# A change to a kernel

A Trainium2 kernel in raw Bass for eight cores. Each change is traced through the code before it is run; then its result is given, and at the end why.

## The inputs

From the reference program:

~~~python
D_MODEL = 1024
BATCH = 8
SEQ = 2048
DEPTH = 1
DEC_BATCH = 128
DEC_SEQ = 4
PAST_LEN = 16384
PAGE_SIZE = 128
D_MIX = D_MODEL
D_POOL = D_MIX // 2
D_CONV = D_MIX - D_POOL
POOL_WINDOWS = (2, 4, 8, 16)
N_POOL_GROUPS = len(POOL_WINDOWS)
POOL_GC = D_POOL // N_POOL_GROUPS
POOL_BUF = max(POOL_WINDOWS) - 1
N_CONV_HEADS = 8
CONV_HEAD_DIM = D_CONV // N_CONV_HEADS
CONV_W = 3
D_FF = 2816
D_IN_PROJ = D_POOL + 3 * D_CONV
RMS_EPS = 1e-6
kernel_name = 'hybrid_pool_shortconv_convffn_step'
def setup_inputs(seed: int = 0) -> dict:
    key = jax.random.key(seed)
    ks = jax.random.split(key, 24)
    f32 = jnp.float32
    nrm = lambda k, s, sc: jax.random.normal(k, s, f32) * sc
    return {
        'x_prompt': nrm(ks[0], (BATCH, SEQ, D_MODEL), 1.0),
        'x_sample': nrm(ks[1], (DEC_BATCH, DEC_SEQ, D_MODEL), 1.0),
        'state_pool': nrm(ks[2], (DEPTH, DEC_BATCH, POOL_BUF, D_POOL), 1.0),
        'state_conv': nrm(ks[3], (DEPTH, DEC_BATCH, CONV_W - 1, D_CONV), 1.0),
        'state_ffn': nrm(ks[4], (DEPTH, DEC_BATCH, CONV_W - 1, 2 * D_FF), 1.0),
        'c_prompt': nrm(ks[5], (BATCH, D_MODEL), 1.0),
        'c_sample': nrm(ks[6], (DEC_BATCH, D_MODEL), 1.0),
        'w_ada': nrm(ks[7], (DEPTH, D_MODEL, 6 * D_MODEL), 0.02),
        'b_ada': nrm(ks[8], (DEPTH, 6 * D_MODEL), 0.02),
        'g_pre_mix': 1.0 + nrm(ks[9], (DEPTH, D_MODEL), 0.05),
        'g_post_mix': 1.0 + nrm(ks[10], (DEPTH, D_MODEL), 0.05),
        'g_pre_ffn': 1.0 + nrm(ks[11], (DEPTH, D_MODEL), 0.05),
        'g_post_ffn': 1.0 + nrm(ks[12], (DEPTH, D_MODEL), 0.05),
        'w_in': nrm(ks[13], (DEPTH, D_MODEL, D_IN_PROJ), D_MODEL ** -0.5),
        'pool_w': nrm(ks[14], (DEPTH, N_POOL_GROUPS, POOL_GC, POOL_GC), POOL_GC ** -0.5),
        'pool_scale': 1.0 + nrm(ks[15], (DEPTH, D_POOL), 0.1),
        'conv_w': nrm(ks[16], (DEPTH, CONV_W, D_CONV), CONV_W ** -0.5),
        'w_out': nrm(ks[17], (DEPTH, D_MIX, D_MODEL), D_MIX ** -0.5),
        'ffn_w_up': nrm(ks[18], (DEPTH, D_MODEL, 2 * D_FF), D_MODEL ** -0.5),
        'ffn_conv_w': nrm(ks[19], (DEPTH, CONV_W, 2 * D_FF), CONV_W ** -0.5),
        'ffn_w_down': nrm(ks[20], (DEPTH, D_FF, D_MODEL), D_FF ** -0.5),
    }
~~~

## The kernel

This version passes the check below. Parts that the changes do not touch are left out, as marked.

~~~python
import numpy as np
from contextlib import ExitStack
import concourse.bass as bass
import concourse.mybir as mybir
from concourse.bass_utils import run_bass_kernel_spmd
F32 = mybir.dt.float32
BF16 = mybir.dt.bfloat16
AF = mybir.ActivationFunctionType
ALU = mybir.AluOpType
NCORES = 8
D = 1024
KC = 8
T = 2048
NS = 16
DS = 4
TS = NS * DS
# ... lines 17 to 22 left out
PB = 15
NV = 196
V_GPRE = 0
V_GFFN = 8
V_BADA = 16
# ... lines 28 to 33 left out
class Region:
# ... lines 35 to 39 left out
    def alias(self, olds):
        for o in olds:
            if o.w is not None:
                self.r.append(o.w)
            self.r.extend(o.r)
# ... lines 45 to 49 left out
class Op:
    __slots__ = ("eng", "fn", "deps", "order", "sig", "need", "dma", "sem", "n", "idx", "cost", "nbytes", "start", "fin")
def _free(ap):
    n = 1
    for s in ap.shape[1:]:
        n *= s
    return n
class Gauge:
    def __init__(self, eng):
        self.eng = eng
        self.us = 0.0
        self.nbytes = 0
    def matmul(self, out, lhsT, rhs, start=True, stop=True):
        n = _free(rhs)
        self.us += max(0.06, 0.00042 * n) if n > 64 else 0.05
# ... lines 65 to 71 stand in the diff
            self.us += 0.1 + 0.0023 * n
        else:
            self.us += base + rate * n
    def tensor_tensor(self, out, a, b, op):
        self._vec(out, 0.15, 0.00105)
    def scalar_tensor_tensor(self, out, a, s, b, op0, op1):
        self._vec(out, 0.21, 0.00105)
    def tensor_scalar(self, out, a, s1, s2, op0, op1=None):
        self._vec(out, 0.17, 0.0006)
# ... lines 81 to 86 left out
    def dma_start(self, out=None, in_=None):
        self.us += 0.9 if self.eng == "pool" else 0.06
# ... lines 89 to 92 left out
class Sched:
# ... lines 94 to 99 left out
    def _mk(self, eng, fn, reads, writes, deps):
# ... lines 101 to 106 left out
        o.sem = None
# ... lines 108 to 127 left out
        o.deps = d
# ... lines 129 to 135 left out
    def op(self, eng, fn, reads=(), writes=(), deps=()):
        return self._mk(eng, fn, reads, writes, deps)
    def dma(self, eng, fn, sem, n, reads=(), writes=(), deps=()):
        o = self._mk(eng, fn, reads, writes, deps)
        o.dma = True
        o.sem = sem
        o.n = n
        sem.count += 16 * n
        o.sig = (sem, sem.count)
        if sem in self.last_sem:
            o.order.add(self.last_sem[sem])
        self.last_sem[sem] = o
# ... lines 148 to 213 left out
    def emit(self, eng, e):
        waited = {}
        for o in self.ops[eng]:
# ... lines 217 to 221 left out
            for s, v in need.items():
                if waited.get(s, 0) < v:
# ... lines 224 to 228 left out
            if o.dma:
                assert len(r) == o.n, (len(r), o.n)
                for i in r:
                    i.then_inc(o.sem.h, 16)
# ... lines 233 to 239 left out
def mm_group(out_ap, lhs_list, rhs_list):
    def fn(e):
        n = len(lhs_list)
        inst = None
        for i in range(n):
            inst = e.matmul(out_ap, lhs_list[i], rhs_list[i], start=(i == 0), stop=(i == n - 1))
        return inst
    return fn
# ... lines 248 to 262 left out
def build_program():
# ... lines 264 to 274 left out
    wada_d = din("w_ada", [D, 6 * D])
    win_d = din("w_in", [D, 2048])
    pw_d = din("pool_w", [512, 128])
    wout_d = din("w_out", [D, D])
# ... lines 279 to 291 left out
    arena = es.enter_context(nc.sbuf_tensor("arena", [128, ARENA_BYTES // 2], BF16))
    cur = [0]
    def alloc(shape, dtype):
        esz = 4 if dtype == F32 else 2
        n = 1
        for s in shape[1:]:
            n *= s
        off = cur[0]
        cur[0] += (n * esz + 31) // 32 * 32
        assert cur[0] <= ARENA_BYTES, ("SBUF arena overflow", cur[0])
        ap = arena[:, off // 2: off // 2 + n * esz // 2]
        if dtype == F32:
            ap = ap.bitcast(F32)
        if len(shape) == 3:
            ap = ap.rearrange("p (a b) -> p a b", b=shape[2])
        elif len(shape) == 4:
            ap = ap.rearrange("p (a b c) -> p a b c", b=shape[2], c=shape[3])
        if shape[0] < 128:
            ap = ap[0:shape[0]]
        return ap
# ... lines 312 to 316 left out
    G1T = alloc([128, KC, 17], F32)
    S1T = alloc([128, KC, 17], F32)
    G2T = alloc([128, KC, 17], F32)
    S2T = alloc([128, KC, 17], F32)
# ... lines 321 to 327 left out
    RING_N = 4
    RING = [alloc([128, KC, 256], BF16) for _ in range(RING_N)]
# ... lines 330 to 339 left out
    ROWB1 = alloc([128, D], F32)
    ROWG1 = alloc([128, D], F32)
# ... lines 342 to 344 left out
    WIN_ = alloc([128, KC, 2048], BF16)
    x_off = cur[0]
    HB = [alloc([128, KC, 512], BF16) for _ in range(2)]
    HS = alloc([128, KC, TS], BF16)
    POOLW = alloc([128, 4, 128], BF16)
    VW = 528
    VB = [alloc([128, VW], F32) for _ in range(4)]
    TT_ = [alloc([128, VW], F32) for _ in range(2)]
    SBW = NS * (PB + DS)
    TP = [alloc([128, SBW], F32) for _ in range(2)]
    QB = [alloc([128, 514], F32) for _ in range(4)]
    XC = alloc([128, 512], F32)
    ACC = alloc([128, 512], F32)
    DB = [alloc([128, 512], BF16) for _ in range(2)]
    VS = alloc([128, 4, NS, PB + DS], F32)
    QS = alloc([128, 4, NS, 2 + DS], F32)
    SMPP = alloc([128, 4, TS + PB], F32)
# ... lines 362 to 368 stand in the diff
    cur[0] = xn1_off
    ROWB2 = alloc([128, D], F32)
    ROWG2 = alloc([128, D], F32)
    assert cur[0] <= x_end
    cur[0] = x_end
    WOUT = alloc([128, KC, D], BF16)
    BY = [alloc([128, KC, 512], BF16) for _ in range(2)]
    BYS = alloc([128, KC, TS], BF16)
    GT1P = alloc([128, D], F32)
    GT1S = alloc([128, D], F32)
    XN2 = [alloc([128, D], BF16) for _ in range(4)]
    p1_end = cur[0]
    XNS = QB[0].bitcast(BF16)[:, 0:D]
    G2COLS = 1024 + TS
    cur[0] = win_off
    H2B = alloc([128, KC, G2COLS], BF16)
    GTP = alloc([128, D], F32)
    GTS = alloc([128, D], F32)
    USB = [alloc([128, 4, NS, 6], F32) for _ in range(2)]
    TSB = [alloc([128, 4, TS], F32) for _ in range(2)]
# ... lines 389 to 391 left out
    TB2 = [alloc([128, 1024], F32) for _ in range(2 * NT2)]
# ... lines 393 to 398 left out
    PS = es.enter_context(nc.psum_tensor("ps", [128, 8, 512], F32))
# ... lines 400 to 404 left out
    K = Sched()
    R = Region
    r_ps = [R("ps%d" % i) for i in range(8)]
    r_ring = [R("ring%d" % i) for i in range(RING_N)]
    s_ring = [new_sem("ring%d" % i) for i in range(RING_N)]
# ... lines 410 to 414 left out
    r_vecs, r_vd, r_sc, r_rep, r_id, r_idb, r_invc, r_eps = [R(n) for n in
                                                             ("vecs", "vd", "sc", "rep", "id", "idb", "invc", "eps")]
    r_g1, r_s1, r_g2, r_s2 = R("g1"), R("s1"), R("g2"), R("s2")
    r_gt1, r_gt = R("gt1"), R("gt")
# ... lines 419 to 425 left out
    def release_xt(i):
        assert i not in xt_free
        xt_free.append(i)
# ... lines 429 to 431 left out
    def finish():
        K.op("sp", None, deps=out_ops)
        K.finalize(esems)
        with nc.Block() as block:
            @block.tensor
            def _(e):
                K.emit("pe", e)
            @block.scalar
            def _(e):
                K.emit("act", e)
            @block.vector
            def _(e):
                K.emit("dve", e)
            @block.gpsimd
            def _(e):
                K.emit("pool", e)
            @block.sync
            def _(e):
                K.emit("sp", e)
        es.close()
        return nc
# ... lines 453 to 462 stand in the diff
    ST_SS1, ST_RS1, ST_SSM, ST_RSM, ST_SS2, ST_RS2, ST_SSF, ST_RSF = range(8)
    r_stat = [[R("stat%d_%d" % (k, t)) for t in range(17)] for k in range(8)]
    def rms_act(src_ap, rows, k_ss, k_rs, t, src_regs, junk, r_junk):
        K.op("act", lambda e: e.activation(out=junk, in_=src_ap, func=AF.Square, accum_out=STAT[0:rows, k_ss, t:t + 1]),
             reads=src_regs, writes=[r_stat[k_ss][t], r_junk])
        K.op("act", lambda e: e.activation(out=STAT[0:rows, k_rs, t:t + 1], in_=STAT[0:rows, k_ss, t:t + 1],
                                           func=AF.Sqrt, bias=EPSB[0:rows, :], scale=1.0 / D),
# ... lines 470 to 473 left out
    def load_x(t, src_d, reads=(), deps=()):
        r0, rows = tile_rows(t)
        xi = next_xt()
        dma1("sp", XT[xi][0:rows, :], src_d[r0:r0 + rows, :], reads=reads, writes=[r_xt[xi]], sem=s_xt[xi], deps=deps)
        return xi
    dma1("sp", CTS, cT_d.rearrange("(kc p) s -> p kc s", p=128), writes=[r_sc])
    dma1("sp", IDF, ident_d, writes=[r_id])
    dma1("sp", VECS, vecs_d, writes=[r_vecs])
    r_poolw = R("poolw")
    r_win = [R("win%d" % i) for i in range(5)]
    r_wout = [R("wout%d" % i) for i in range(2)]
    r_xn1 = [R("xn1_%d" % i) for i in range(4)]
    r_xn2 = [R("xn2_%d" % i) for i in range(4)]
    r_xns = R("xns")
    xload = {}
    def h_load(t, deps=()):
        xload[t] = load_x(t, x_d, deps=deps)
    def h_buf(t):
        return (XN2[0], r_xn2[0]) if t == 16 else (XN1[t % 4], r_xn1[t % 4])
    def h_act(t):
        r0, rows = tile_rows(t)
        xi = xload[t]
        xn, r_xn = h_buf(t)
        rms_act(XT[xi][0:rows, :], rows, ST_SS1, ST_RS1, t, [r_xt[xi]], xn[0:rows, :], r_xn)
    def h_dve(t):
        r0, rows = tile_rows(t)
        xi = xload.pop(t)
        xn, r_xn = h_buf(t)
        rms_recip(rows, ST_RS1, t)
        K.op("dve", lambda e: e.tensor_scalar(xn[0:rows, :], XT[xi][0:rows, :], STAT[0:rows, ST_RS1, t:t + 1], None, ALU.mult),
             reads=[r_xt[xi], r_stat[ST_RS1][t]], writes=[r_xn])
        release_xt(xi)
# ... lines 506 to 513 stand in the diff
    def _invc(e):
        inst = None
        for g, w in enumerate(WIN):
            for t in range(w - 1):
# ... lines 518 to 523 left out
    def _vd(e):
        e.tensor_scalar(VD[:, 0:8], VECS[:, V_BADA + 8:V_BADA + 16], 1.0, None, ALU.add)
        return e.tensor_scalar(VD[:, 8:16], VECS[:, V_BADA + 24:V_BADA + 32], 1.0, None, ALU.add)
    K.op("dve", _vd, reads=[r_vecs], writes=[r_vd])
    def _rep(e):
        e.tensor_copy(REP[:, :, 0:128], SC[:, :, 0:1].to_broadcast([128, KC, 128]))
        return e.tensor_copy(REP[:, :, 128:192].rearrange("p k (s r) -> p k s r", r=DS),
                             SC[:, :, 1:17].unsqueeze(3).to_broadcast([128, KC, NS, DS]))
    K.op("dve", _rep, reads=[r_sc], writes=[r_rep])
    r_vb = [R("vb%d" % i) for i in range(4)]
# ... lines 534 to 540 stand in the diff
    r_smpp = [R("smpp%d" % i) for i in range(4)]
    r_smpt = [R("smpt%d" % i) for i in range(4)]
    r_smp2 = [R("smp2%d" % i) for i in range(4)]
    r_smp2t = [R("smp2t%d" % i) for i in range(4)]
    r_stg = [R("stg%d" % i) for i in range(3)]
    r_rows1, r_rows2 = R("rows1"), R("rows2")
    r_hb = [[R("hb%d_%d" % (i, k)) for k in range(4)] for i in range(2)]
    r_hs = R("hs")
    r_by = [[R("by%d_%d" % (c, k)) for k in range(KC)] for c in range(4)]
    r_bys = [R("bys%d" % k) for k in range(KC)]
    dma1("sp", STG0[0:120, :], stp_d[0:120, :], writes=[r_stg[0]])
    dma1("sp", STG1[0:120, :], stp_d[120:240, :], writes=[r_stg[1]])
    dma1("sp", STG2[0:32, :], stc_d, writes=[r_stg[2]])
# ... lines 554 to 563 left out
    dma1("pool", POOLW, pw_d.rearrange("(g c) d -> c g d", c=128), writes=[r_poolw])
# ... lines 565 to 574 left out
    def h_ev(gi, bank, eng, GT, ST, r_mod, dst, c0, r_dst):
        def f(e):
            inst = None
            for kk in range(2):
                kc = 2 * gi + kk
# ... lines 580 to 585 left out
        K.op(eng, f, reads=[r_ps[bank]] + r_mod, writes=[r_dst])
    def samp_tr_ev(bank, xn, r_xn, GT, ST, r_mod, dst, c0, r_dst):
        K.op("pe", tr_group([psb(bank)[:, kc * 128:kc * 128 + TS] for kc in range(KC)],
                            [xn[0:TS, kc * 128:(kc + 1) * 128] for kc in range(KC)], IDB[0:TS, 0:TS]),
             reads=[r_xn, r_idb], writes=[r_ps[bank]])
        src = psb(bank).rearrange("p (k n) -> p k n", k=KC)[:, :, 0:TS].rearrange("p k (s r) -> p k s r", r=DS)
        o_ = dst[:, :, c0:c0 + TS].rearrange("p k (s r) -> p k s r", r=DS)
        chain(K, "dve", [lambda e: e.tensor_tensor(o_, src, GT[:, :, 1:17].unsqueeze(3).to_broadcast([128, KC, NS, DS]), ALU.mult),
                         lambda e: e.tensor_tensor(o_, o_, ST[:, :, 1:17].unsqueeze(3).to_broadcast([128, KC, NS, DS]), ALU.add)],
              [r_ps[bank]] + r_mod, [r_dst])
    def h_T(c, gi, bank, eng):
        h_tr(gi, bank, XN1, r_xn1)
        h_ev(gi, bank, eng, G1T, S1T, [r_g1, r_s1], HB[c % 2], 0, r_hb[c % 2][gi])
    def ada_piece(vec, p, bank, dst, r_dst, bcol, gcol):
        i = ada.pop((vec, p))
        def f(e):
            inst = None
            for q in range(2):
                for kc in range(KC):
                    inst = e.matmul(PS[:, bank, q * 18:(q + 1) * 18], RING[i][:, kc, q * 128:(q + 1) * 128], SC[:, kc, :],
                                    start=(kc == 0), stop=(kc == KC - 1))
            return inst
        K.op("pe", f, reads=[r_ring[i], r_sc], writes=[r_ps[bank]])
        src = PS[:, bank, 0:36].rearrange("p (q s) -> p q s", q=2)[:, :, 0:17]
        d = dst[:, 2 * p:2 * p + 2, :]
        b = (VD if gcol is not None else VECS)[:, bcol + 2 * p:bcol + 2 * p + 2].unsqueeze(2).to_broadcast([128, 2, 17])
        fns = [lambda e: e.tensor_tensor(d, src, b, ALU.add)]
        if gcol is not None:
            g_ = VECS[:, gcol + 2 * p:gcol + 2 * p + 2].unsqueeze(2).to_broadcast([128, 2, 17])
            fns.append(lambda e: e.tensor_tensor(d, d, g_, ALU.mult))
        chain(K, "dve", fns, [r_ps[bank], r_vd, r_vecs], [r_dst])
    def gate_piece(vec, p, bank, rowb, rowg, r_rows, dstP, dstS, r_dst):
        i = ada.pop((vec, p))
        sl = slice(p * 256, (p + 1) * 256)
        def f(e):
            inst = None
            for (M, m0, n0) in ((128, 0, 0), (TS, 128, 256)):
                for kc in range(KC):
                    inst = e.matmul(PS[0:M, bank, n0:n0 + 256], REP[:, kc, m0:m0 + M], RING[i][:, kc, :],
                                    start=(kc == 0), stop=(kc == KC - 1))
            return inst
        K.op("pe", f, reads=[r_ring[i], r_rep], writes=[r_ps[bank]])
        for (M, n0, dst) in ((128, 0, dstP), (TS, 256, dstS)):
            chain(K, "dve", [lambda e, M=M, n0=n0, dst=dst: e.tensor_tensor(dst[0:M, sl], PS[0:M, bank, n0:n0 + 256], rowb[0:M, sl], ALU.add),
                             lambda e, M=M, dst=dst: e.tensor_tensor(dst[0:M, sl], dst[0:M, sl], rowg[0:M, sl], ALU.mult)],
                  [r_ps[bank], r_rows], [r_dst])
    for h, (stg, rg) in enumerate(((STG0, r_stg[0]), (STG1, r_stg[1]))):
        K.op("pe", tr_group([PS[:, 2 + h, g * 120:(g + 1) * 120] for g in range(4)],
                            [stg[0:120, g * 128:(g + 1) * 128] for g in range(4)], IDF[0:120, 0:120]),
             reads=[rg, r_id], writes=[r_ps[2 + h]])
        K.op("act", lambda e, h=h: e.activation(
            out=VS[:, :, h * 8:(h + 1) * 8, 0:PB],
            in_=PS[:, 2 + h, 0:480].rearrange("p (g s r) -> p g s r", g=4, r=PB), func=AF.Copy),
            reads=[r_ps[2 + h]], writes=r_vs)
    K.op("pe", tr_group([PS[:, 3, j * 32:(j + 1) * 32] for j in range(4)],
                        [STG2[0:32, j * 128:(j + 1) * 128] for j in range(4)], IDF[0:32, 0:32]),
         reads=[r_stg[2], r_id], writes=[r_ps[3]])
    K.op("act", lambda e: e.activation(
        out=QS[:, :, :, 0:2], in_=PS[:, 3, 0:128].rearrange("p (j s r) -> p j s r", j=4, r=2), func=AF.Copy),
        reads=[r_ps[3]], writes=r_qs)
    start_banks = [6, 7, 0, 1]
    for gi in range(4):
        h_tr(gi, start_banks[gi], XN1, r_xn1)
    for p in range(4):
        ada_piece(1, p, 4 + p % 2, G1T, r_g1, 0, V_GPRE)
        ada_load(0, p)
    last = None
    for p in range(4):
        ada_piece(0, p, 4 + p % 2, S1T, r_s1, V_BADA, None)
    dma1("pool", WIN_[:, :, 0:512], win_d[:, 0:512].rearrange("(kc p) n -> p kc n", p=128), writes=[r_win[0]])
# ... lines 656 to 669 stand in the diff
            for (o_, l_, r_, st, sp_) in jobs:
# ... lines 671 to 689 stand in the diff
        cur_lo = 16
        scur = 0
        for lev in range(g + 1, 0, -1):
            sh = 1 << (lev - 1)
            bounds.append((sh, max(cur_lo, sh)))
            cur_lo = max(cur_lo - sh, 0)
        bounds.reverse()
        srcb, rsrc = V, rV
        for n_, (sh, lo_) in enumerate(bounds):
            dstb, rdst = TT_[n_ % 2], r_tt[n_ % 2]
            K.op("dve", lambda e, dstb=dstb, srcb=srcb, lo_=lo_, sh=sh: e.tensor_tensor(
                dstb[:, lo_:528], srcb[:, lo_:528], srcb[:, lo_ - sh:528 - sh], ALU.add), reads=[rsrc], writes=[rdst])
            srcb, rsrc = dstb, rdst
        Sw, rSw = srcb, rsrc
        Dt, rD = DB[g % 2], r_db[g % 2]
        fns = [lambda e: e.scalar_tensor_tensor(Dt, Sw[:, 16:528], 1.0 / w, V[:, 16:528], ALU.mult, ALU.subtract)]
        if c == 0:
            fns.append(lambda e: e.tensor_tensor(Sw[:, 16:32], Sw[:, 16:32], INVC[:, g, :], ALU.mult))
            fns.append(lambda e: e.tensor_tensor(Dt[:, 0:16], Sw[:, 16:32], V[:, 16:32], ALU.subtract))
        chain(K, "dve", fns, [rSw, rV, r_invc], [rD, rSw])
        if c < 3:
            K.op("pool", lambda e: e.tensor_copy(V[:, 1:16], V[:, 513:528]), reads=[], writes=[rV])
        else:
            K.op("pool", lambda e: e.tensor_copy(SMPP[:, g, TS:TS + PB], V[:, 513:528]), reads=[rV], writes=[r_smpt[g]])
# ... lines 714 to 775 stand in the diff
            K.op("pool", lambda e: e.tensor_copy(Q[:, 0:2], Q[:, 512:514]), reads=[], writes=[rQ])
# ... lines 777 to 787 stand in the diff
    r_yd = [R("yd%d" % t) for t in range(17)]
    def O_load(t):
        oload[t] = load_x(t, x_d)
    def post_b1(t, b, xi, k_ss, k_rs, GTt, r_gtt, final):
        r0, rows = tile_rows(t)
        psv = PS[0:rows, b:b + 2, :].rearrange("p a n -> p (a n)")
        rms_act(psv, rows, k_ss, k_rs, t, [r_ps[b], r_ps[b + 1]], TMP[0:rows, :], r_tmp)
        rms_recip(rows, k_rs, t)
# ... lines 796 to 802 stand in the diff
    def O_mm(t, b):
        r0, rows = tile_rows(t)
        if t == 16:
            lhs = [BYS[:, kc, :] for kc in range(KC)]
            rr = r_bys
        else:
            lhs = [BY[(t // 4) % 2][:, kc, (t % 4) * 128:(t % 4 + 1) * 128] for kc in range(KC)]
            rr = r_by[t // 4]
        for hb in range(2):
            K.op("pe", mm_group(PS[0:rows, b + hb, :], lhs, [WOUT[:, kc, hb * 512:(hb + 1) * 512] for kc in range(KC)]),
                 reads=rr + [r_wout[hb]], writes=[r_ps[b + hb]])
        GTt = GT1S if t == 16 else GT1P
        post_b1(t, b, oload[t], ST_SSM, ST_RSM, GTt, r_gt1, False)
    def b2_buf(t):
        return (XNS, r_xns) if t == 16 else (XN2[t % 4], r_xn2[t % 4])
    def b2_act(t):
        r0, rows = tile_rows(t)
        xi = oload[t]
        xn, r_xn = b2_buf(t)
        rms_act(XT[xi][0:rows, :], rows, ST_SS2, ST_RS2, t, [r_xt[xi]], xn[0:rows, :], r_xn)
    def b2_dve(t):
        r0, rows = tile_rows(t)
        xi = oload.pop(t)
        xn, r_xn = b2_buf(t)
        rms_recip(rows, ST_RS2, t)
        K.op("dve", lambda e: e.tensor_scalar(xn[0:rows, :], XT[xi][0:rows, :], STAT[0:rows, ST_RS2, t:t + 1], None, ALU.mult),
             reads=[r_xt[xi], r_stat[ST_RS2][t]], writes=[r_xn])
        release_xt(xi)
    r_h2 = [[R("h2_%d_%d" % (c, k)) for k in range(4)] for c in range(4)]
    r_h2s = R("h2s")
    def h2_T(c, gi, bank, eng):
        h_tr(gi, bank, XN2, r_xn2)
        dst, c0 = (H2A if c < 2 else H2B), (c % 2) * 512
# ... lines 836 to 927 stand in the diff
    r_xns.alias(r_qb[0:1] + r_qb[1:2])
    K.dma("sp", lambda e: [e.dma_start(out=ROWB2, in_=rows_d[2:3, :].to_broadcast([128, D])),
                           e.dma_start(out=ROWG2, in_=rows_d[3:4, :].to_broadcast([128, D]))], next_misc(), 2, writes=[r_rows2])
    gate2 = [lambda p=p: gate_piece(5, p, 4, ROWB2, ROWG2, r_rows2, GTP, GTS, r_gt) for p in range(4)]
    ffn_wi = {}
    def ffn_load(gi, i):
        if i < NPAIR and (gi, i) not in ffn_wi:
            ffn_wi[(gi, i)] = ring_load(wup_d[:, i * 256:(i + 1) * 256])
    def state_out():
        K.op("pe", tr_group([PS[0:TS + PB, 5, g * 128:(g + 1) * 128] for g in range(4)],
                            [SMPP[:, g, :] for g in range(4)], IDF), reads=r_smpp + r_smpt + [r_id], writes=[r_ps[5]])
        K.op("act", lambda e: e.activation(out=TT_[0][0:TS + PB, 0:512], in_=PS[0:TS + PB, 5, :], func=AF.Copy),
             reads=[r_ps[5]], writes=[r_tt[0]])
        K.op("pe", tr_group([PS[0:34, 5, j * 128:(j + 1) * 128] for j in range(4)],
                            [SMP2[:, j, :] for j in range(4)], IDF), reads=r_smp2 + r_smp2t + [r_id], writes=[r_ps[5]])
        K.op("act", lambda e: e.activation(out=TT_[1][0:34, 0:512], in_=PS[0:34, 5, :], func=AF.Copy),
             reads=[r_ps[5]], writes=[r_tt[1]])
        out_ops.append(K.dma("sp", lambda e: [e.dma_start(out=nps_d[s, PB - DS:PB, :], in_=TT_[0][s * DS:(s + 1) * DS, 0:512])
                                              for s in range(NS)] + [e.dma_start(out=npp_d, in_=TT_[0][TS:TS + PB, 0:512])],
                             next_misc(), NS + 1, reads=[r_tt[0]]))
        out_ops.append(K.dma("sp", lambda e: [e.dma_start(out=ncs_d, in_=TT_[1][0:32, 0:512]),
# ... lines 949 to 985 stand in the diff
    r_t2 = [R("t2_%d" % i) for i in range(2 * NT2)]
    r_usb = [R("usb%d" % i) for i in range(2)]
    r_tsb = [R("tsb%d" % i) for i in range(2)]
    for rr in r_g + r_gs + r_t2:
        rr.alias(p1x + [r_xns, r_rows2] + r_xn1)
    for rr in r_usb + r_tsb:
        rr.alias(r_win)
# ... lines 993 to 1000 left out
    def p1y():
        for rr in r_wdnq + [r_stf] + r_stfp:
            rr.alias(r_wout + [r for c in range(4) for r in r_by[c]] + r_bys + [r_gt1] + r_xn2)
    def load_wdn(q):
        K.dma("pool", lambda e: [e.dma_start(out=WDN[:, q * 6:min(NPAIR, (q + 1) * 6), :],
                                             in_=wdn_d[q * 768:min(DFF, (q + 1) * 768), :].rearrange("(kc p) n -> p kc n", p=128))],
# ... lines 1007 to 1010 left out
    def ffn_state_piece(n, bank):
        q0, q1 = n * 8, min(NCH, n * 8 + 8)
        nq = q1 - q0
        dma1("sp", STA[0:32, 0:nq * 128], stf_d[:, q0 * 128:q1 * 128], writes=[r_sta], sem=s_sta)
# ... lines 1015 to 1036 left out
    def ffn_group(gi, hook):
        samp = (gi == 1)
# ... lines 1039 to 1041 left out
        def chunk(i, ab):
# ... lines 1043 to 1047 left out
            bs = 6 + pb % 2
            psv = PS[:, b0:b0 + 2, :].rearrange("p a n -> p (a n)")
            psx = PS[:, bs, q * TS:(q + 1) * TS]
            jobs = []
# ... lines 1052 to 1084 left out
        def samp_prep(pb):
            us, rus = USB[pb % 2], r_usb[pb % 2]
            K.op("pool", lambda e: e.tensor_copy(us[:, :, :, 0:2], STF[:, 4 * pb:4 * pb + 4, 0:32].rearrange("p c (s r) -> p c s r", r=2)),
                 reads=[r_stf], writes=[rus])
        def samp_evict(pb):
            us, rus = USB[pb % 2], r_usb[pb % 2]
# ... lines 1091 to 1094 left out
        def samp_conv(pb):
            us, rus = USB[pb % 2], r_usb[pb % 2]
# ... lines 1097 to 1261 left out
~~~

## The check

Each version is built for the chip and then run in the instruction-level simulator with its race detector on. The run must end, and the outputs must be finite and agree with the reference within bounds. A version can fail by a data race, a semaphore race, a deadlock, NaN or inf, wrong values, a read of memory that it has not written, or a refusal by the build. The simulator fills memory that was never written with NaN and refuses most reads of bytes that still belong to an earlier tile. The race detector takes semaphore waits and drains, with what follows from them, as order. Queue order serves between TensorE's matmuls and transposes, except in the row-tile case below; on another engine it does not order a compute instruction's write after an earlier compute instruction's read, whatever the distance. It also counts as data races, when nothing orders them, two engines on one PSUM bank and 32-partition quadrant, reads included; two matmuls from different row tiles of one tiling mode into one bank and quadrant; and two Pool instructions in which different Q7 cores both read or both write the same 16 partitions, the cores being counted from each operand's start partition. A wait on an engine's compute instruction covers its earlier compute instructions. Most reads of SBUF or PSUM bytes last written under another tensor's name are refused, padding included.

## Change 1, to the kernel above

~~~diff
--- before.py
+++ after.py
@@ -65,7 +65,7 @@
     def transpose(self, out, in_, ident):
         self.us += 0.17 if in_.dtype == F32 else 0.085
     def activation(self, out=None, in_=None, func=None, bias=None, scale=None, accum_out=None):
-        self.us += 0.2 + 0.0008 * _free(in_) + (0.2 if accum_out is not None else 0.0) + (0.08 if scale is not None else 0.0)
+        self.us += 0.2 + 0.0008 * _free(in_) + (0.2 if accum_out is not None else 0.0) + (0.1 if scale is not None else 0.0)
     def _vec(self, out, base, rate):
         n = _free(out)
         if self.eng == "pool":
@@ -362,7 +362,7 @@
     SMP2 = alloc([128, 4, 34], F32)
     XCS = alloc([128, TS], F32)
     ACCS = alloc([128, TS], F32)
-    DBS = alloc([128, TS], BF16)
+    DBS = [alloc([128, TS], BF16) for _ in range(2)]
     xn1_off = cur[0]
     XN1 = [alloc([128, D], BF16) for _ in range(4)]
     x_end = cur[0]
@@ -453,10 +453,10 @@
     def dma1(eng, out_ap, in_ap, reads=(), writes=(), sem=None, deps=()):
         return K.dma(eng, lambda e: [e.dma_start(out=out_ap, in_=in_ap)], sem if sem is not None else next_misc(), 1,
                      reads=reads, writes=writes, deps=deps)
-    def ring_load(src):
+    def ring_load(src, deps=()):
         i = ring_i[0] % RING_N
         ring_i[0] += 1
-        dma1("pool", RING[i], src.rearrange("(kc p) n -> p kc n", p=128), writes=[r_ring[i]], sem=s_ring[i])
+        dma1("pool", RING[i], src.rearrange("(kc p) n -> p kc n", p=128), writes=[r_ring[i]], sem=s_ring[i], deps=deps)
         return i
     def tile_rows(t):
         return (t * 128, 128) if t < 16 else (T, TS)
@@ -506,8 +506,8 @@
     for t in range(4):
         h_load(t)
     ada = {}
-    def ada_load(vec, p):
-        ada[(vec, p)] = ring_load(wada_d[:, vec * D + p * 256:vec * D + (p + 1) * 256])
+    def ada_load(vec, p, deps=()):
+        ada[(vec, p)] = ring_load(wada_d[:, vec * D + p * 256:vec * D + (p + 1) * 256], deps)
     for p in range(4):
         ada_load(1, p)
     K.op("dve", lambda e: e.memset(EPSB, EPS), writes=[r_eps])
@@ -534,7 +534,8 @@
     r_qb = [R("qb%d" % i) for i in range(4)]
     r_tt = [R("tt%d" % i) for i in range(2)]
     r_tp = [R("tp%d" % i) for i in range(2)]
-    r_xc, r_acc, r_xcs, r_accs, r_dbs = R("xc"), R("acc"), R("xcs"), R("accs"), R("dbs")
+    r_xc, r_acc, r_xcs, r_accs = R("xc"), R("acc"), R("xcs"), R("accs")
+    r_dbs = [R("dbs%d" % i) for i in range(2)]
     r_db = [R("db%d" % i) for i in range(2)]
     r_vs = [R("vs%d" % i) for i in range(4)]
     r_qs = [R("qs%d" % i) for i in range(4)]
@@ -656,14 +657,12 @@
     for j in range(4):
         dma1("pool", WIN_[:, :, 512 + 384 * j:512 + 384 * (j + 1)],
              win_d[:, 512 + 384 * j:512 + 384 * (j + 1)].rearrange("(kc p) n -> p kc n", p=128), writes=[r_win[1 + j]])
-    for p in range(4):
-        ada_load(2, p)
-    for hb in range(2):
-        dma1("pool", WOUT[:, :, hb * 512:(hb + 1) * 512],
-             wout_d[:, hb * 512:(hb + 1) * 512].rearrange("(kc p) n -> p kc n", p=128), writes=[r_wout[hb]])
     for gi in range(4):
         h_ev(gi, start_banks[gi], ("act", "dve")[gi % 2], G1T, S1T, [r_g1, r_s1], HB[0], 0, r_hb[0][gi])
-    SMPBANK = 7
+    misc_b = [0]
+    def misc_bank():
+        misc_b[0] += 1
+        return 6 + misc_b[0] % 2
     def mm_seq(jobs):
         def f(e):
             inst = None
@@ -671,19 +670,20 @@
                 inst = e.matmul(o_, l_, r_, start=st, stop=sp_)
             return inst
         return f
-    def proj(c, bank, col0, samp, scol):
+    def proj(c, bank, col0, sbank, scol):
         jobs = []
         for kc in range(KC):
             w = WIN_[:, kc, col0:col0 + 128]
             jobs.append((PS[:, bank, :], w, HB[c % 2][:, kc, :], kc == 0, kc == KC - 1))
-            if samp:
-                jobs.append((PS[:, SMPBANK, scol:scol + TS], w, HS[:, kc, :], kc == 0, kc == KC - 1))
+            if sbank is not None:
+                jobs.append((PS[:, sbank, scol:scol + TS], w, HS[:, kc, :], kc == 0, kc == KC - 1))
         return jobs
     BP = 5
     def P_item(c, g, samp):
         w = WIN[g]
-        op = K.op("pe", mm_seq(proj(c, BP, g * 128, samp, 0)), reads=[r_win[0]] + r_hb[c % 2] + ([r_hs] if samp else []),
-                  writes=[r_ps[BP]] + ([r_ps[SMPBANK]] if samp else []))
+        sbank = misc_bank() if samp else None
+        op = K.op("pe", mm_seq(proj(c, BP, g * 128, sbank, 0)), reads=[r_win[0]] + r_hb[c % 2] + ([r_hs] if samp else []),
+                  writes=[r_ps[BP]] + ([r_ps[sbank]] if samp else []))
         V, rV = VB[g], r_vb[g]
         K.op("act", lambda e: e.activation(out=V[:, 16:528], in_=PS[:, BP, :], func=AF.Copy), reads=[r_ps[BP]], writes=[rV])
         bounds = []
@@ -714,62 +714,52 @@
         if samp:
             v3 = VS[:, g, :, :]
             vf = VS[:, g, :, :].rearrange("p s r -> p (s r)")
-            ps3 = PS[:, SMPBANK, 0:TS]
+            ps3 = PS[:, sbank, 0:TS]
             def f_ev(e):
                 e.activation(out=v3[:, :, PB:PB + DS], in_=ps3.rearrange("p (s r) -> p s r", r=DS), func=AF.Copy)
                 return e.activation(out=SMPP[:, g, 0:TS], in_=ps3, func=AF.Copy)
-            K.op("act", f_ev, reads=[r_ps[SMPBANK]], writes=[r_vs[g], r_smpp[g]])
+            K.op("act", f_ev, reads=[r_ps[sbank]], writes=[r_vs[g], r_smpp[g]])
             srcb, rsrc = vf, r_vs[g]
             for n_ in range(g + 1):
                 sh = 1 << n_
                 lo_ = sh
                 dstb, rdst = TP[n_ % 2], r_tp[n_ % 2]
-                K.op("pool", lambda e, dstb=dstb, srcb=srcb, lo_=lo_, sh=sh: e.tensor_tensor(
+                K.op("dve", lambda e, dstb=dstb, srcb=srcb, lo_=lo_, sh=sh: e.tensor_tensor(
                     dstb[:, lo_:SBW], srcb[:, lo_:SBW], srcb[:, lo_ - sh:SBW - sh], ALU.add), reads=[rsrc], writes=[rdst])
                 srcb, rsrc = dstb, rdst
             s3 = srcb.rearrange("p (s r) -> p s r", r=PB + DS)
-            K.op("dve", lambda e: e.scalar_tensor_tensor(DBS.rearrange("p (s r) -> p s r", r=DS), s3[:, :, PB:PB + DS],
+            K.op("dve", lambda e: e.scalar_tensor_tensor(DBS[g % 2].rearrange("p (s r) -> p s r", r=DS), s3[:, :, PB:PB + DS],
                                                          1.0 / w, v3[:, :, PB:PB + DS], ALU.mult, ALU.subtract),
-                 reads=[rsrc, r_vs[g]], writes=[r_dbs])
+                 reads=[rsrc, r_vs[g]], writes=[r_dbs[g % 2]])
         return op
     def PW_item(c, g, samp):
         Dt, rD = DB[g % 2], r_db[g % 2]
-        K.op("pe", mm_group(PS[:, BP, :], [POOLW[:, g, :]], [Dt]), reads=[r_poolw, rD], writes=[r_ps[BP]])
+        bk = misc_bank()
+        K.op("pe", mm_group(PS[:, bk, :], [POOLW[:, g, :]], [Dt]), reads=[r_poolw, rD], writes=[r_ps[bk]])
         psc = VECS[:, V_PSC + g:V_PSC + g + 1]
-        K.op("act", lambda e: e.activation(out=BY[c % 2][:, g, :], in_=PS[:, BP, :], func=AF.Copy, scale=psc),
-             reads=[r_ps[BP], r_vecs], writes=[r_by[c][g]])
+        K.op("act", lambda e: e.activation(out=BY[c % 2][:, g, :], in_=PS[:, bk, :], func=AF.Copy, scale=psc),
+             reads=[r_ps[bk], r_vecs], writes=[r_by[c][g]])
         if samp:
-            K.op("pe", mm_group(PS[:, SMPBANK, 0:TS], [POOLW[:, g, :]], [DBS]), reads=[r_poolw, r_dbs], writes=[r_ps[SMPBANK]])
-            K.op("act", lambda e: e.activation(out=BYS[:, g, :], in_=PS[:, SMPBANK, 0:TS], func=AF.Copy, scale=psc),
-                 reads=[r_ps[SMPBANK], r_vecs], writes=[r_bys[g]])
-    def V_item(c, j, samp, mid):
+            bs = misc_bank()
+            K.op("pe", mm_group(PS[:, bs, 0:TS], [POOLW[:, g, :]], [DBS[g % 2]]), reads=[r_poolw, r_dbs[g % 2]], writes=[r_ps[bs]])
+            K.op("act", lambda e: e.activation(out=BYS[:, g, :], in_=PS[:, bs, 0:TS], func=AF.Copy, scale=psc),
+                 reads=[r_ps[bs], r_vecs], writes=[r_bys[g]])
+    def V_item(c, j, samp):
         bx, bc, bb = 2, 3, 4
+        sbank = misc_bank() if samp else None
         for n_, bk in enumerate((bx, bc, bb)):
-            K.op("pe", mm_seq(proj(c, bk, 512 + 384 * j + 128 * n_, samp, 64 + 64 * n_)),
+            K.op("pe", mm_seq(proj(c, bk, 512 + 384 * j + 128 * n_, sbank, 64 * n_)),
                  reads=[r_win[1 + j]] + r_hb[c % 2] + ([r_hs] if samp else []),
-                 writes=[r_ps[bk]] + ([r_ps[SMPBANK]] if samp else []))
+                 writes=[r_ps[bk]] + ([r_ps[sbank]] if samp else []))
         w0 = VECS[:, V_CW + 0 * 4 + j:V_CW + 0 * 4 + j + 1]
         w1 = VECS[:, V_CW + 1 * 4 + j:V_CW + 1 * 4 + j + 1]
         w2 = VECS[:, V_CW + 2 * 4 + j:V_CW + 2 * 4 + j + 1]
         Q, rQ = QB[j], r_qb[j]
         K.op("act", lambda e: e.activation(out=XC, in_=PS[:, bx, :], func=AF.Copy), reads=[r_ps[bx]], writes=[r_xc])
         K.op("dve", lambda e: e.tensor_tensor(Q[:, 2:514], PS[:, bc, :], XC, ALU.mult), reads=[r_ps[bc], r_xc], writes=[rQ])
-        if samp:
-            sb = PS[:, SMPBANK, 64:256]
-            q3 = QS[:, j, :, :]
-            K.op("act", lambda e: e.activation(out=XCS, in_=sb[:, 0:TS], func=AF.Copy), reads=[r_ps[SMPBANK]], writes=[r_xcs])
-        mid_dve = mid()
         K.op("act", lambda e: e.activation(out=ACC, in_=Q[:, 2:514], func=AF.Copy, scale=w2), reads=[rQ, r_vecs], writes=[r_acc])
-        mid_dve()
         K.op("dve", lambda e: e.scalar_tensor_tensor(ACC, Q[:, 1:513], w1, ACC, ALU.mult, ALU.add), reads=[rQ, r_vecs], writes=[r_acc])
-        if samp:
-            K.op("dve", lambda e: e.tensor_tensor(q3[:, :, 2:6], sb[:, TS:2 * TS].rearrange("p (s r) -> p s r", r=DS),
-                                                  XCS.rearrange("p (s r) -> p s r", r=DS), ALU.mult),
-                 reads=[r_ps[SMPBANK], r_xcs], writes=[r_qs[j]])
         K.op("dve", lambda e: e.scalar_tensor_tensor(ACC, Q[:, 0:512], w0, ACC, ALU.mult, ALU.add), reads=[rQ, r_vecs], writes=[r_acc])
-        if samp:
-            a3 = ACCS.rearrange("p (s r) -> p s r", r=DS)
-            K.op("dve", lambda e: e.tensor_scalar(a3, q3[:, :, 2:2 + DS], w2, None, ALU.mult), reads=[r_qs[j], r_vecs], writes=[r_accs])
         K.op("dve", lambda e: e.tensor_tensor(BY[c % 2][:, 4 + j, :], ACC, PS[:, bb, :], ALU.mult),
              reads=[r_acc, r_ps[bb]], writes=[r_by[c][4 + j]])
         if c < 3:
@@ -777,11 +767,20 @@
         else:
             K.op("pool", lambda e: e.tensor_copy(SMP2[:, j, 32:34], Q[:, 512:514]), reads=[rQ], writes=[r_smp2t[j]])
         if samp:
+            sb = PS[:, sbank, 0:3 * TS]
+            q3 = QS[:, j, :, :]
+            a3 = ACCS.rearrange("p (s r) -> p s r", r=DS)
+            K.op("act", lambda e: e.activation(out=XCS, in_=sb[:, 0:TS], func=AF.Copy), reads=[r_ps[sbank]], writes=[r_xcs])
+            K.op("dve", lambda e: e.tensor_tensor(q3[:, :, 2:6], sb[:, TS:2 * TS].rearrange("p (s r) -> p s r", r=DS),
+                                                  XCS.rearrange("p (s r) -> p s r", r=DS), ALU.mult),
+                 reads=[r_ps[sbank], r_xcs], writes=[r_qs[j]])
+            K.op("act", lambda e: e.activation(out=a3, in_=q3[:, :, 2:2 + DS], func=AF.Copy, scale=w2),
+                 reads=[r_qs[j], r_vecs], writes=[r_accs])
             chain(K, "dve", [
                 lambda e: e.scalar_tensor_tensor(a3, q3[:, :, 1:1 + DS], w1, a3, ALU.mult, ALU.add),
                 lambda e: e.scalar_tensor_tensor(a3, q3[:, :, 0:DS], w0, a3, ALU.mult, ALU.add)], [r_qs[j], r_vecs], [r_accs])
             K.op("dve", lambda e: e.tensor_tensor(BYS[:, 4 + j, :], ACCS, sb[:, 2 * TS:3 * TS], ALU.mult),
-                 reads=[r_accs, r_ps[SMPBANK]], writes=[r_bys[4 + j]])
+                 reads=[r_accs, r_ps[sbank]], writes=[r_bys[4 + j]])
             K.op("pool", lambda e: e.tensor_copy(SMP2[:, j, 0:32].rearrange("p (s r) -> p s r", r=2), q3[:, :, 4:6]),
                  reads=[r_qs[j]], writes=[r_smp2[j]])
     oload = {}
@@ -796,7 +795,7 @@
         K.op("dve", lambda e: e.scalar_tensor_tensor(TMP[0:rows, :], psv, STAT[0:rows, k_rs, t:t + 1], GTt[0:rows, :],
                                                      ALU.mult, ALU.mult),
              reads=[r_ps[b], r_ps[b + 1], r_stat[k_rs][t], r_gtt], writes=[r_tmp])
-        K.op("dve" if final else "pool",
+        K.op("dve",
              lambda e: e.tensor_tensor(XT[xi][0:rows, :], TMP[0:rows, :], XT[xi][0:rows, :], ALU.add),
              reads=[r_tmp], writes=[r_xt[xi]])
         return dma1("sp", y_d[r0:r0 + rows, :], XT[xi][0:rows, :], reads=[r_xt[xi]], writes=[r_yd[t]], sem=s_o_xt[xi])
@@ -836,92 +835,74 @@
         h_ev(gi, bank, eng, G2T, S2T, [r_g2, r_s2], dst, c0, r_h2[c][gi])
     K.dma("sp", lambda e: [e.dma_start(out=ROWB1, in_=rows_d[0:1, :].to_broadcast([128, D])),
                            e.dma_start(out=ROWG1, in_=rows_d[1:2, :].to_broadcast([128, D]))], next_misc(), 2, writes=[r_rows1])
-    def nomid():
-        return lambda: None
-    def mid_h(tiles, b2=()):
-        def mid():
-            for t in tiles:
+    gate1 = [lambda p=p: gate_piece(2, p, misc_bank(), ROWB1, ROWG1, r_rows1, GT1P, GT1S, r_gt1) for p in range(4)]
+    H2Areg = [r_h2[c][k] for c in range(2) for k in range(4)]
+    def h2_all(c):
+        for gi in range(4):
+            h2_T(c, gi, misc_bank(), "act" if gi < 3 else "dve")
+    def o_tile(t, b):
+        O_load(t)
+        O_mm(t, b)
+    def b2(t):
+        b2_act(t)
+        b2_dve(t)
+    later = {}
+    def at(n, f):
+        later.setdefault(n, []).append(f)
+    firsts = {}
+    for n in range(16):
+        c, s = n // 4, n % 4
+        samp = (c == 1)
+        if 0 <= n - 5:
+            o_tile(n - 5, 0)
+        if n == 10:
+            for rr in H2Areg:
+                rr.alias(r_stg + [r_rows1])
+            h2_all(0)
+        if n == 14:
+            h2_all(1)
+        if 0 <= n - 6:
+            b2(n - 6)
+        if c < 3:
+            for t in {0: [0], 1: [1], 2: [2, 3]}.get(s, []):
+                t = 4 * (c + 1) + t
+                h_load(t, deps=[firsts[("P", max(0, n - 1))]] if 0 < n < 4 else [])
                 h_act(t)
-            for t in b2:
-                b2_act(t)
-            def d():
-                for t in tiles:
-                    h_dve(t)
-                for t in b2:
-                    b2_dve(t)
-            return d
-        return mid
-    gate1 = [lambda p=p: gate_piece(2, p, BP, ROWB1, ROWG1, r_rows1, GT1P, GT1S, r_gt1) for p in range(4)]
-    H2Areg = [r_h2[c][k] for c in range(2) for k in range(4)]
-    pend_b2 = []
-    pw_gate = None
-    for c in range(4):
-        samp = (c == 1)
-        for s in range(4):
-            if c == 1:
-                otiles = {2: [0, 1], 3: [2, 3]}.get(s, [])
-            elif c >= 2:
-                otiles = [4 * (c - 1) + s]
-            else:
-                otiles = []
-            hts = []
-            if c < 3:
-                hts = {0: [0], 1: [1], 2: [2, 3]}.get(s, [])
-                hts = [4 * (c + 1) + k for k in hts]
-                if c == 0 and s == 2:
-                    hts = hts + [16]
-            if c == 2 and s == 1 or c == 3 and s == 1:
-                if c == 2:
-                    for rr in H2Areg:
-                        rr.alias(r_stg + [r_rows1])
+                h_dve(t)
+            if n == 2:
+                h_load(16, deps=[firsts[("P", 1)]])
+                h_act(16)
+                h_dve(16)
+            if s == 3:
                 for gi in range(4):
-                    h2_T(c - 2, gi, 6 + gi % 2, ("act", "dve")[gi % 2])
-            op = P_item(c, s, samp)
-            if c == 0 and s == 0:
-                first_p = op
-            for t in hts:
-                h_load(t, deps=[first_p] if c == 0 else [])
-            for t in otiles[:1]:
-                O_load(t)
-            if c == 1 and s == 1:
-                gate1[0](); gate1[1]()
-                ada_load(4, 0); ada_load(4, 1)
-            if c == 1 and s == 2:
-                gate1[2](); gate1[3]()
-                ada_load(4, 2); ada_load(4, 3)
-            b2l = pend_b2
-            pend_b2 = []
-            V_item(c, s, samp, mid_h(hts, b2l))
-            PW_item(c, s, samp)
-            if c == 1 and s == 3:
-                for p in range(2):
-                    ada_piece(4, p, BP, G2T, r_g2, 8, V_GFFN)
-                    ada_load(3, p)
-            if c == 2 and s == 0:
-                for p in range(2, 4):
-                    ada_piece(4, p, BP, G2T, r_g2, 8, V_GFFN)
-                    ada_load(3, p)
-                for p in range(2):
-                    ada_piece(3, p, BP, S2T, r_s2, V_BADA + 16, None)
-                    ada_load(5, p)
-                for p in range(2, 4):
-                    ada_piece(3, p, BP, S2T, r_s2, V_BADA + 16, None)
-                    ada_load(5, p)
-            if s == 3 and c < 3:
-                for gi in range(2):
-                    h_T(c + 1, gi, 6 + gi, ("act", "dve")[gi % 2])
-            for n_, t in enumerate(otiles):
-                if n_ > 0:
-                    O_load(t)
-                O_mm(t, 0)
-                pend_b2.append(t)
-            if s == 3 and c < 3:
-                for gi in range(2, 4):
-                    h_T(c + 1, gi, 4 + gi, ("act", "dve")[gi % 2])
+                    h_T(c + 1, gi, misc_bank(), "act" if gi < 3 else "dve")
                 if c == 0:
-                    samp_tr_ev(2, XN2[0], r_xn2[0], G1T, S1T, [r_g1, r_s1], HS, 0, r_hs)
+                    samp_tr_ev(misc_bank(), XN2[0], r_xn2[0], G1T, S1T, [r_g1, r_s1], HS, 0, r_hs)
+        firsts[("P", n)] = P_item(c, s, samp)
+        V_item(c, s, samp)
+        if n >= 1:
+            PW_item((n - 1) // 4, (n - 1) % 4, (n - 1) // 4 == 1)
+        if n < 4:
+            ada_load(2, n, deps=[firsts[("P", n)]])
+        if n == 3:
+            for hb in range(2):
+                dma1("pool", WOUT[:, :, hb * 512:(hb + 1) * 512],
+                     wout_d[:, hb * 512:(hb + 1) * 512].rearrange("(kc p) n -> p kc n", p=128), writes=[r_wout[hb]])
+        if n == 4:
+            for p in range(4):
+                gate1[p]()
+                ada_load(4, p)
+        if n in (7, 8):
+            for p in (2 * (n - 7), 2 * (n - 7) + 1):
+                ada_piece(4, p, misc_bank(), G2T, r_g2, 8, V_GFFN)
+                ada_load(3, p)
+        if n == 9:
+            for p in range(4):
+                ada_piece(3, p, misc_bank(), S2T, r_s2, V_BADA + 16, None)
+                ada_load(5, p)
+    PW_item(3, 3, False)
     p1x = ([r for i in range(2) for r in r_hb[i]] + [r_hs, r_poolw] + r_vb + r_tt + r_tp + r_qb +
-           [r_xc, r_acc, r_xcs, r_accs, r_dbs] + r_db + r_vs + r_qs + r_smpp + r_smpt + r_smp2 + r_smp2t)
+           [r_xc, r_acc, r_xcs, r_accs] + r_dbs + r_db + r_vs + r_qs + r_smpp + r_smpt + r_smp2 + r_smp2t)
     for rr in [r for c in (2, 3) for r in r_h2[c]] + [r_h2s, r_gt]:
         rr.alias(r_win)
     r_rows2.alias(r_xn1)
@@ -949,37 +930,28 @@
                                               e.dma_start(out=ncp_d, in_=TT_[1][32:34, 0:512])],
                              next_misc(), 2, reads=[r_tt[1]]))
         out_ops.append(dma1("sp", nps_d[:, 0:PB - DS, :], stp_d.rearrange("(s r) f -> s r f", r=PB)[:, DS:PB, :]))
-    def b2(t):
-        b2_act(t)
-        b2_dve(t)
-    O_load(16)
-    O_mm(16, 2)
-    O_load(12)
-    b2(11)
-    O_mm(12, 0)
-    state_out()
-    O_load(13)
+    o_tile(16, 2)
+    o_tile(11, 0)
+    b2(10)
     b2(16)
-    h2_T(2, 0, 6, "act")
-    h2_T(2, 1, 7, "dve")
     gate2[0]()
     ffn_load(0, 0)
-    O_mm(13, 2)
-    h2_T(2, 2, 6, "act")
-    h2_T(2, 3, 7, "dve")
-    O_load(14)
-    b2(12)
+    o_tile(12, 2)
+    state_out()
+    b2(11)
+    h2_all(2)
     gate2[1]()
     ffn_load(0, 1)
-    O_mm(14, 0)
-    O_load(15)
-    b2(13)
+    o_tile(13, 0)
+    b2(12)
     gate2[2]()
     ffn_load(0, 2)
-    O_mm(15, 2)
-    b2(14)
+    o_tile(14, 2)
+    b2(13)
     gate2[3]()
     ffn_load(0, 3)
+    o_tile(15, 0)
+    b2(14)
     samp_tr_ev(6, XNS, r_xns, G2T, S2T, [r_g2, r_s2], H2B, 1024, r_h2s)
     r_g = [R("g%d" % i) for i in range(NPAIR)]
     r_gs = [R("gs%d" % i) for i in range(NPAIR // 2)]
~~~

### Trace

1. Hunks in order.
   - Gauge: activation scale cost 0.08 to 0.1.
   - `DBS` and `r_dbs` become pairs; `ring_load` and `ada_load` take `deps`.
   - The loads of (2,p) and WOUT move into the loop. `SMPBANK` = 7 becomes `misc_bank()`, which alternates 7, 6.
   - `P_item`: the sample part uses `sbank`; the TP adds move from pool to dve.
   - `PW_item`: banks 6/7 replace BP, with `DBS[g % 2]`.
   - `V_item`: sample columns 0/64/128; the `w2` product on ACCS moves to act; `mid` is removed.
   - `post_b1`: the add is always on dve.
   - Main loop rewritten over n = 0..15; `PW_item` lags by one; O tiles lag by five, b2 by six. The tail is reordered.

2. DBS space. The extra buffer is 64·2 = 128 bytes. `ROWB2` and `ROWG2` take 2·4096 = 8192 bytes at `xn1_off`, and the four `XN1` take 4·2048 = 8192, so `assert cur[0] <= x_end` still holds. The arena total cannot be formed from the printed lines, and the growth is small.

3. Can two users of 6/7 collide? `V_item` with samp takes one sbank, and no `misc_bank()` call lies between its matmuls and its last read, `sb[:, 2 * TS:3 * TS]`. Every user names `r_ps[bank]` in reads or writes. For bank reads by two engines: act copies `sb[:, 0:TS]` to XCS. The dve product reads `r_xcs`, so it follows. The act product reads `q3` and `w2`, both in SBUF. The last dve read follows through `r_accs`. No concurrent pair remains.

4. Accumulation flags. `proj` interleaves a group in `bank` with one in `sbank`, which are different banks. In sbank the groups at columns 0, 64 and 128 run one after another, each finished before the next start. The Trainium skill's PSUM page says that a start clears bits over the bank and leaves the data, so finished columns survive. `sb` is now `PS[:, sbank, 0:192]`, matching `64 * n_`.

5. TP adds on dve. g = 3 alternates TP0, TP1, TP0, TP1. Within an item each read-after-write wait on the previous level also covers the older read of the buffer being overwritten. Across items: g = 0's `scalar_tensor_tensor` reads TP0 on dve and g = 1's level 0 writes TP0 on dve. Is that write after read ordered, if the scheduler skips a same-engine one? Between them stand g = 1's TT levels, where level 1 reads level 0's output on dve, and the `chain` that reads `rSw`. Those waits target dve instructions issued after the old read and so cover it. Addresses are unchanged from the pool version, so the low edge elements have the same status; their initialisation would be in lines left out.

6. PW lag. `PW_item` for n-1 follows `P_item` n. P(5) writes DB[1] and DBS[1]; PW(4) reads DB[0] and DBS[0]. P(6) writes DB[0] after PW(4)'s read, and regions order it. Samp for PW holds at n = 5..8, that is items 4..7. PW(15) is called after the loop.

7. BY reuse. `r_by[0]` and `r_by[2]` are different regions over BY[0]. Does a write for c = 2 race with a tile of c = 0? Tile 3 is issued at the head of n = 8, before P(8) and V(8). V(8)'s dve write to BY[0][:, 4] reads `r_ps[4]` and waits for a PE group issued after `O_mm(3)`. Such a wait covers earlier PE instructions, and the PSUM page says that matmuls complete in program order. Tile 7 at n = 12 sits likewise before V(12) writes BY[1]. PW(8) and PW(12) come still later, at n = 9 and 13. This needs PE to keep issue order; finalize is left out, and nothing printed shows a reorder.

8. BY complete before use? Tile 0 at n = 5 needs PW(3), issued at n = 4. Tile 4 at n = 9 needs PW(7) at n = 8. Tile 8 at n = 13 needs PW(11) at n = 12. Tile 12 comes after PW(15). Tile 16 needs BYS, which PW(7) completes. All precede.

9. XN2. `h_act(16)` and then `h_dve(16)` write XN2[0] at n = 2 and `samp_tr_ev` reads it at n = 3; b2(0) writes it at n = 6. `h2_all(0)` at n = 10 reads tiles 0..3, the last written by b2(3) at n = 9, and b2(4) follows it. `h2_all(1)` at n = 14 precedes b2(8). `h2_all(2)` follows b2(11) and precedes b2(12). No tile is overwritten early.

10. Ring slots. (2,p), (4,p), (3,p) and (5,p) each use slot p. At n = 4 `gate1[p]` reads slot p before `ada_load(4, p)`. At n = 7 and 8 the pieces (4,p) precede the (3,p) loads, and at n = 9 (3,p) precedes (5,p). `gate2[p]` pops (5,p) before `ffn_load`. Every pop finds its key. The bank is evaluated when the lambda is called.

11. Modulation and gates. G2T finishes at n = 8 and S2T at n = 9, before `h2_all(0)` at n = 10. GT1 finishes at n = 4, before tile 0. The WOUT loads at n = 3 precede it too. The H2A alias at n = 10 follows the last reads of `r_rows1`, at n = 4.

12. XT slots. The start holds four at once. In the loop the live set is tiles n-6, n-5 and one h tile, at most three. The tail peaks at 10, 16, 11, three again. In the tail `r_xns` is aliased to the QB regions before b2(16).

13. Could a new dependency form a cycle? `ada_load(2, n)` waits on P(n), already issued and fed by pool DMAs placed earlier. `h_load` at n = 1 and 2 waits on P(0) and P(1). Dependencies all point backwards in program order, so none closes a loop.

14. The dve add in `post_b1`: it reads `r_tmp` and writes `r_xt`. The next `post_b1` writes TMP first on act, across engines, and is ordered by the region. `b2_dve` reads XT with a declared dependency. The act `w2` product has a pointer scale and fp32 SBUF operands, the same kind as the existing ACC instruction. The prior dve read of ACCS is in `r_accs`.

15. Weighing. No step ended in a failure. The riskiest new access is the BY write of V(8) and V(12) against `O_mm` of tiles 3 and 7 under another region name. It closes by `reads=[r_acc, r_ps[bb]]`, whose PE group stands behind `o_tile(n - 5, 0)`. The forecast is a pass, with a data race through left-out scheduler lines as the remaining risk.

Verdict before the run: it passes the check (chance of passing: 83 in 100).

### Result

The version passed the check. It also gave the right result on a Trainium2 chip.

## Why change 1 passed

A near version read memory that it had not written, or went out of bounds:

~~~text
RuntimeError: Attempt to read data for sbuf tensor arena (id: 6) accessed memory that's uninitialized
~~~

From that version to this one (the hunks that bear on the fault; 9 others are left out):

~~~diff
--- before.py
+++ after.py
@@ -884,11 +885,10 @@
         if n < 4:
             ada_load(2, n, deps=[firsts[("P", n)]])
-        if n in (4, 5):
-            hb = n - 4
-            dma1("pool", WOUT[:, :, hb * 512:(hb + 1) * 512],
-                 wout_d[:, hb * 512:(hb + 1) * 512].rearrange("(kc p) n -> p kc n", p=128), writes=[r_wout[hb]],
-                 deps=[firsts[("P", 3)]])
-        if n in (4, 5):
-            for p in (2 * (n - 4), 2 * (n - 4) + 1):
+        if n == 3:
+            for hb in range(2):
+                dma1("pool", WOUT[:, :, hb * 512:(hb + 1) * 512],
+                     wout_d[:, hb * 512:(hb + 1) * 512].rearrange("(kc p) n -> p kc n", p=128), writes=[r_wout[hb]])
+        if n == 4:
+            for p in range(4):
                 gate1[p]()
                 ada_load(4, p)
~~~

The rule comes from the code: a region orders a read only after writers already issued, so the load must stand before its reader in program order. The tightest place is the head of n = 5. `o_tile(n - 5, 0)` runs `O_mm(0)`, which reads both halves of WOUT, and `post_b1` reads all 1024 columns of `GT1P`.

In this version `if n == 3:` issues both WOUT loads, and `if n == 4:` runs all four `gate1[p]()`. Both stand before that head. `reads=rr + [r_wout[hb]]` and `r_gtt` then wait on real writers.

The near version had `if n in (4, 5):` for both blocks, at the end of the body. WOUT half 1, columns 512 to 1023, was issued at the end of n = 5, after tile 0's matmuls. Gate pieces 2 and 3 also came then, so `GT1P` columns 512 to 1023 were unwritten as well. The check fills unwritten memory with NaN and refuses the read.

The message names only `arena`, which holds both buffers. The likely read is the matmul over `WOUT[:, kc, 512:1024]`, because the `GT1P` read follows the matmuls of the same tile. The nine other hunks between the two versions are not printed, so they cannot be judged here.

The trace in hindsight. Step 11 decided it: "GT1 finishes at n = 4, before tile 0. The WOUT loads at n = 3 precede it too." Step 8 made the same comparison for BY.

Step 12 names a wrong live set for the loop, "tiles n-6, n-5 and one h tile". `b2(n - 6)` releases its slot before `h_load`, so the live set is tiles n-6 and n-5, then n-5 and one h tile: two. Its bound of three still holds, and the tail does reach three.

Step 15 named the BY reuse as the riskiest access; the near run shows the WOUT and gate order was the one that broke. The pass settles, for the simulator, the write order that step 5 asked about. Step 5's low-edge claim, step 7's PE order and step 2's arena total rested on left-out lines. The chip result was also right.

To carry over. When a software-pipelined loop is rewritten with a lag, compare the iteration that issues each weight-load half and gate piece with the first iteration that reads the whole buffer, counting position within the body. A region wait cannot cover a writer issued later.
